# A change to a kernel

A Trainium2 kernel in Tile for eight cores. Each change is traced through the code before it is run; then its result is given, and at the end why.

## The inputs

From the reference program:

~~~python
D_MODEL = 1024
BATCH = 1
SEQ = 512
DEPTH = 2
CTX_LEN = 256
GRID_W = 64
HEAD_DIM = 64
N_Q_HEADS = 8
N_KV_HEADS = 2
Q_PER_KV = N_Q_HEADS // N_KV_HEADS
ATTN_WIDTH = N_Q_HEADS * HEAD_DIM
KV_WIDTH = N_KV_HEADS * HEAD_DIM
WINDOW = 128
Q_BLOCK = 128
ROPE_BASE = 10000.0
ROPE_PAIRS_PER_AXIS = HEAD_DIM // 4
CONV_WIDTH = 256
CONV_K = 3
SSM_WIDTH = 256
SSM_GROUP = 16
SSM_GROUPS = SSM_WIDTH // SSM_GROUP
SSM_STATE = 64
MIX_WIDTH = ATTN_WIDTH + CONV_WIDTH + SSM_WIDTH
IN_WIDTH = ATTN_WIDTH + 2 * KV_WIDTH + 3 * CONV_WIDTH + SSM_WIDTH
D_FF = 4 * D_MODEL
N_MOD = 6
EPS = 1e-6
NEG_INF = -1e30
kernel_name = 'hybrid_dit_parallel_groups'
~~~

The reference program's inputs, by name, type and shape, before any split over the cores:

~~~text
x: bfloat16 [1, 512, 1024]
c: bfloat16 [1, 1024]
ctx: bfloat16 [1, 256, 1024]
c_ctx: bfloat16 [1024]
w_ada: bfloat16 [2, 1024, 6144]
b_ada: bfloat16 [2, 6144]
norm_g: bfloat16 [2, 4, 1024]
w_in: bfloat16 [2, 1024, 1792]
conv_w: bfloat16 [2, 3, 256]
attn_sink: bfloat16 [2, 8]
ssm_lam_re: bfloat16 [2, 2, 16, 64]
ssm_lam_im: bfloat16 [2, 2, 16, 64]
ssm_log_dt: bfloat16 [2, 2, 16]
ssm_b_re: bfloat16 [2, 2, 16, 64, 16]
ssm_b_im: bfloat16 [2, 2, 16, 64, 16]
ssm_c_re: bfloat16 [2, 2, 16, 16, 64]
ssm_c_im: bfloat16 [2, 2, 16, 16, 64]
ssm_d: bfloat16 [2, 256]
w_glu: bfloat16 [2, 256, 256]
b_glu: bfloat16 [2, 256]
w_out: bfloat16 [2, 1024, 1024]
w_mlp_in: bfloat16 [2, 1024, 4096]
w_mlp_out: bfloat16 [2, 4096, 1024]
~~~

## The kernel

This version passes the check below. Parts that the changes do not touch are left out, as marked.

~~~python
import contextlib
import numpy as np
import ml_dtypes
import concourse.bass as bass
from concourse import mybir
A = mybir.AluOpType
AF = mybir.ActivationFunctionType
AX = mybir.AxisListType
BF = mybir.dt.bfloat16
F32 = mybir.dt.float32
RG = [list(range(8))]
ALL = ("core_a", "core_b", "hbm")
EPS = 1e-6
TWO_PI = 6.283184
MAGIC = 12582912.0
def input_shard_spec():
    return {
        "x": (None, ALL, None),
        "ctx": (None, ALL, None),
        "c": (None, ALL),
        "c_ctx": (ALL,),
        "w_ada": (None, ALL, None),
        "conv_w": (None, None, ALL),
        "attn_sink": (None, ALL),
        "ssm_lam_re": (None, None, ALL, None),
        "ssm_lam_im": (None, None, ALL, None),
        "ssm_log_dt": (None, None, ALL),
        "ssm_b_re": (None, None, ALL, None, None),
        "ssm_b_im": (None, None, ALL, None, None),
        "ssm_c_re": (None, None, ALL, None, None),
        "ssm_c_im": (None, None, ALL, None, None),
        "ssm_d": (None, ALL),
        "w_mlp_in": (None, None, ALL),
        "w_mlp_out": (None, ALL, None),
    }
def _constants():
    bf = ml_dtypes.bfloat16
    eye = np.eye(128, dtype=np.float32)
    out = {}
    out["ident"] = eye.astype(bf)
    a = np.arange(128)
    up = np.where(a[None, :] >= a[:, None], 0.0, -1e30)
    lo = np.where(a[None, :] <= a[:, None], 0.0, -1e30)
    out["mask"] = np.stack([up, lo], 1).astype(bf)
    perm = np.zeros((128, 128), np.float32)
    for d in range(128):
        b = d % 32
        pair = d + 16 if b < 16 else d - 16
        perm[pair, d] = 1.0
    out["perm"] = perm.astype(bf)
    t = np.arange(512)
    freqs = 10000.0 ** (-np.arange(16, dtype=np.float32) / 16)
    cos = np.zeros((128, 512), np.float32)
    sin = np.zeros((128, 512), np.float32)
    for d in range(128):
        e = d % 64
        pos = (t // 64) if e < 32 else (t % 64)
        ang = pos.astype(np.float32) * freqs[e % 16]
        cos[d] = np.cos(ang)
        sin[d] = np.sin(ang) * (-1.0 if (e % 32) < 16 else 1.0)
    out["rope"] = np.stack([cos, sin], 1).astype(bf)
    selu = np.zeros((128, 2, 240), np.float32)
    for g in range(2):
        for i in range(16):
            selu[96 + 16 * g + i, g, 112 + i] = 1.0
    out["selu"] = selu.astype(bf)
    sely = np.zeros((128, 2, 8, 32), np.float32)
    for g in range(2):
        for j in range(8):
            for i in range(16):
                sely[16 * j + i, g, j, 16 * g + i] = 1.0
    out["sely"] = sely.astype(bf)
    brev = np.zeros((128, 128), np.float32)
    for j in range(8):
        for i in range(16):
            brev[16 * (7 - j) + i, 16 * j + i] = 1.0
    out["brev"] = brev.astype(bf)
    jj = np.zeros((128, 2, 9), np.float32)
    jj[:] = np.arange(9)
    out["jpow"] = jj
    rc = np.zeros((128, 2, 96), np.float32)
    rc[:, 0, :] = np.arange(96)
    rc[:, 1, :] = 95 - np.arange(96)
    out["rotc"] = rc
    return out
def kernel(tc, ins, outs):
    nc = tc.nc
    out = outs[0]
    V, S, G, T = nc.vector, nc.scalar, nc.gpsimd, nc.tensor
    pid = nc.sync.partition_id()
    kvh = nc.sync.snap(pid >> 2)
    def tt(o, a, b, op=A.mult, eng=None):
        (eng or V).tensor_tensor(out=o, in0=a, in1=b, op=op)
    def ts(o, a, s1, op0, s2=None, op1=None, eng=None):
        if op1 is None:
            (eng or V).tensor_scalar(out=o, in0=a, scalar1=s1, scalar2=None, op0=op0)
        else:
            (eng or V).tensor_scalar(out=o, in0=a, scalar1=s1, scalar2=s2, op0=op0, op1=op1)
    def act(o, a, f, **k):
        S.activation(out=o, in_=a, func=f, **k)
    def mm(o, l, r, start, stop):
        T.matmul(out=o, lhsT=l, rhs=r, start=start, stop=stop)
    with tc.sbuf_pool(name="cst", bufs=1) as cst, tc.sbuf_pool(name="wk", bufs=1) as wk, tc.sbuf_pool(
        name="rot", bufs=2
    ) as rot, tc.psum_pool(name="ps", bufs=8) as pp, contextlib.ExitStack() as stk:
        stk.enter_context(tc.manual_schedule())
        uid = [0]
        def sb(shape, dt, name, pool=None, tag=None):
            return (pool or wk).tile(shape, dt, name=name, tag=tag or name)
        def psum(dt=F32):
            uid[0] += 1
            return pp.tile([128, 512 if dt == F32 else 1024], dt, name="ps%d" % uid[0], tag="ps")
        con = {}
        S.preload_act_table_set("natural_log_exp_and_others")
        def const(name, q=None, tl=None):
            arr = CONST[name]
            h = nc.inline_tensor(arr, name="c_" + name)
            tl = tl or sb(list(arr.shape), BF if arr.dtype != np.float32 else F32, "k_" + name, cst)
            (q or nc.sync).dma_start(out=tl[:], in_=h[:])
            con[name] = tl
            return tl
        CONST = _constants()
        def load(o, i, q=None):
            (q or nc.sync).dma_start(out=o, in_=i)
        crow = sb([2, 128], BF, "crow")
        load(crow[0:1, :], ins["c"][:, :])
        load(crow[1:2, :], ins["c_ctx"][:].unsqueeze(0))
        ident = const("ident", nc.scalar)
        wada = [[sb([128, n], BF, "wada%d_%d" % (l, i), tag="wada%d" % i) for i, n in enumerate((2048, 4096))] for l in range(2)]
        def load_ada(l, i, step=2048):
            lo, n = (0, 2048) if i == 0 else (2048, 4096)
            for q in range(0, n, step):
                load(wada[l][i][:, q : q + step], ins["w_ada"][l, :, lo + q : lo + q + step])
        load_ada(0, 0, 1024)
        xt = sb([96, 1024], BF, "xt")
        load(xt[0:64, :], ins["x"][0])
        load(xt[64:96, :], ins["ctx"][0])
        dtr = sb([4, 2], BF, "dtr")
        load(dtr[:], ins["ssm_log_dt"].rearrange("l d g -> (l d) g"), nc.scalar)
        rows2 = sb([72, 128], BF, "rows2")
        load(rows2[0:64, :], ins["norm_g"].rearrange("l i (k p) -> (l i k) p", p=128), nc.scalar)
        load(rows2[64:68, :], ins["ssm_lam_re"].rearrange("l d g n -> (l d) (g n)"), nc.scalar)
        load(rows2[68:72, :], ins["ssm_lam_im"].rearrange("l d g n -> (l d) (g n)"), nc.scalar)
        jpow = const("jpow", nc.scalar)
        rows1 = sb([96, 128], BF, "rows1")
        load(rows1[:], ins["b_ada"].rearrange("l (a b) -> (l a) b", b=128))
        win = [sb([128, 8, 320], BF, "win%d" % l) for l in range(2)]
        def load_win(l):
            wi = ins["w_in"][l].rearrange("(k p) n -> p k n", p=128)
            cols = [(192 + 32 * j, 32, pid * 32 + 768 + 256 * j) for j in range(4)]
            cols += [(0, 64, pid * 64)] + [(64 + 64 * j, 64, kvh * 64 + 512 + 128 * j) for j in range(2)]
            return [
                lambda o=o, n=n, i=i: load(win[l][:, :, o : o + n], wi[:, :, bass.ds(i, n)]) for o, n, i in cols
            ]
        winp0 = load_win(0)
        for f in winp0:
            f()
        braw = [sb([128, 4, 16], BF, "braw%d" % r) for r in range(2)]
        craw = [sb([128, 64], BF, "craw%d" % r) for r in range(2)]
        cn = ("ssm_c_re", "ssm_c_im")
        for r in range(2):
            load(craw[r][:], ins[cn[r]].rearrange("l d g i n -> (l d g i) n"))
        dr = sb([4, 16], BF, "dr")
        load(dr[:], ins["ssm_d"].rearrange("l (g i) -> (l g) i", g=2))
        cwr = sb([6, 32], BF, "cwr")
        load(cwr[:], ins["conv_w"].rearrange("l t c -> (l t) c"))
        snk = sb([1, 2], BF, "snk")
        load(snk[:], ins["attn_sink"].rearrange("l o -> o l"))
        for r, bn in enumerate(("ssm_b_re", "ssm_b_im")):
            load(braw[r][:], ins[bn].rearrange("l d g n i -> (g n) (l d) i"))
        wglu = [sb([128, 8, 256], BF, "wglu%d" % l, tag="wglu") for l in range(2)]
        bglu = [sb([128, 256], BF, "bglu%d" % l, tag="bglu") for l in range(2)]
        wout = [sb([128, 8, 1024], BF, "wout%d" % l, tag="wout") for l in range(2)]
        w1 = [sb([128, 8, 512], BF, "w1_%d" % l, tag="w1") for l in range(2)]
        w2 = [sb([128, 4, 1024], BF, "w2_%d" % l, tag="w2") for l in range(2)]
        def load_glu(l):
            load(wglu[l][96:128], ins["w_glu"][l].rearrange("(r p) n -> p r n", p=32))
            load(bglu[l][96:97, :], ins["b_glu"][l].unsqueeze(0))
        def load_out(l):
            for h in range(2):
                rs = slice(4 * h, 4 * h + 4)
                for p0, n, c0 in ((0, 64, 0), (64, 32, 512), (96, 32, 768)):
                    load(
                        wout[l][p0 : p0 + n, rs],
                        ins["w_out"][l, c0 + 4 * n * h : c0 + 4 * n * h + 4 * n, :].rearrange("(r p) n -> p r n", p=n),
                    )
        def load_mlp1(l):
            v1 = ins["w_mlp_in"][l].rearrange("(k p) n -> p k n", p=128)
            for q in range(0, 8, 2):
                load(w1[l][:, q : q + 2], v1[:, q : q + 2])
        def load_mlp2(l):
            v2 = ins["w_mlp_out"][l].rearrange("(k p) n -> p k n", p=128)
            for q in range(0, 4, 2):
                load(w2[l][:, q : q + 2], v2[:, q : q + 2])
        def gate(dst, src):
            G.tensor_copy(out=dst, in_=src)
        dtx = sb([4, 2, 64], BF, "dtx")
        G.tensor_copy(out=dtx[:], in_=dtr[:].unsqueeze(2).to_broadcast([4, 2, 64]))
        onesd = sb([128, 128], BF, "onesd")
        G.memset(onesd[:], 1.0 / 1024)
        one = sb([128, 128], BF, "one")
        G.memset(one[:], 1.0)
        nident = sb([128, 128], BF, "nident")
        G.tensor_scalar(out=nident[:], in0=ident[:], scalar1=-1.0, scalar2=None, op0=A.mult)
        epsb = sb([128, 1], F32, "epsb")
        G.memset(epsb[:], EPS)
# ... lines 207 to 214 left out
        def warm(n, rhs=None):
            p = psum()
            r = cp[:, 2].rearrange("p r j i -> p (r j i)") if rhs is None else rhs
            for q in range(n):
                mm(p[:, 0 : r.shape[-1]], onesd[:], r, True, True)
        def transpose_rows(src, n, name, dt=F32, m=128):
            p = psum(BF)
            T.transpose(out=p[0:m, 0:n], in_=src, identity=ident[0:n, 0:n])
            o = sb([m, n], dt, name)
            V.tensor_copy(out=o[:], in_=p[0:m, 0:n])
            return o
# ... lines 226 to 237 left out
        def mod_mm(l, i, now=True):
            n = 16 if i == 0 else 32
            p = psum()
            for q in range(n):
                mm(p[:, 2 * q : 2 * q + 2], wada[l][i][:, 128 * q : 128 * q + 128], csil[:], True, True)
            mine = sb([128, n * 2], F32, "modm%d%d" % (l, i))
            def out_():
                act(mine[:], p[:, 0 : 2 * n], AF.Copy)
                return mine
            return out_() if now else out_
        def mod_ag(l, i, mine):
            n = 16 if i == 0 else 32
            every = sb([128, 8, n * 2], F32, "mode%d%d" % (l, i), tag="mode%d" % i)
            with tc.collective(replica_groups=RG, shared_outs=[every[:]], sems=1, stream="mod%d%d" % (l, i)) as ccx:
                (r,) = ccx.sems
                k = ccx.remote_dma_broadcast_einops(every[:], mine[:], remote_sem=r, repeat="R p f -> S p R f")
                ccx.wait_inc(r, k, acquire=[every[:]])
            return every
        def mod_sum(l, i, every):
            m0, m1 = (0, 2) if i == 0 else (2, 6)
            n = (m1 - m0) * 8
            mv = modv[l][:, m0:m1].rearrange("p m k v -> p (m k v)")
            V.tensor_reduce(out=mv, in_=every[:].rearrange("p r f -> p f r"), axis=AX.X, op=A.add)
            mv3 = modv[l][:, m0:m1].rearrange("p m k v -> p (m k) v")
            b0 = 48 * l + 8 * m0
            tt(mv3, mv3, badd[:, b0 : b0 + n].unsqueeze(2).to_broadcast([128, n, 2]), A.add)
# ... lines 264 to 293 left out
        def reduce_turns(o, a, tmp, eng=None):
            ts(tmp, a, MAGIC, A.add, -MAGIC, A.add, eng=eng)
            tt(o, a, tmp, A.subtract, eng=eng)
# ... lines 297 to 319 left out
        def gvec(l, i):
            return r2[:, 32 * l + 8 * i : 32 * l + 8 * i + 8].unsqueeze(2).to_broadcast([128, 8, 2])
        def expand(vec, F, name, dt=BF):
            o = sb([128, 8, F], dt, name, tag=name[:-2])
            G.tensor_copy(out=o[:, :, 0:64], in_=vec[:, :, 0:1].to_broadcast([128, 8, 64]))
            if F > 64:
                G.tensor_copy(out=o[:, :, 64:96], in_=vec[:, :, 1:2].to_broadcast([128, 8, 32]))
            return o
        def scale_col(l, mi, gi, name):
            v = sb([128, 8, 2], F32, name + "v")
            V.scalar_tensor_tensor(out=v[:], in0=modv[l][:, mi], scalar=1.0, in1=gvec(l, gi), op0=A.add, op1=A.mult)
            return v
        def affine_vecs(l, mi, gi, F, name):
            shb = sb([128, 8, 2], BF, "shb" + name, tag="shb" + name[:-2])
            G.tensor_copy(out=shb[:], in_=modv[l][:, mi - 1])
            return expand(scale_col(l, mi, gi, "S" + name)[:], F, "S" + name), shb
        def gate_vec(l, mi, gi, F, name):
            v = sb([128, 8, 2], F32, name + "v")
            tt(v[:], modv[l][:, mi], gvec(l, gi))
            return expand(v[:], F, name)
        def ag_tiles(F, tag):
            return [
                sb([128, 2, 8, 2, F], BF, "ag%s0" % tag, rot, tag="ag0"),
                sb([128, 8, 4, F], BF, "ag%s1" % tag, rot, tag="ag1"),
            ]
        AGP = ((0, 2), (2, 4), (4, 8))
        def ag_piece(ag, q):
            return ag[0][:, q] if q < 2 else ag[1][:]
# ... lines 348 to 365 left out
        ag = ag_tiles(96, "x0")
        with tc.collective(replica_groups=RG, shared_outs=[t[:] for t in ag], sems=3, stream="agx0") as c:
            ns = []
            for q, (k0, k1) in enumerate(AGP):
# ... lines 370 to 378 left out
                ns.append(
                    c.remote_dma_broadcast_einops(
                        ag_piece(ag, q), a0[:, s4], remote_sem=c.sems[q], repeat="R p k f -> S p R k f"
                    )
                )
            for q in range(3):
                c.wait_inc(c.sems[q], ns[q], acquire=[ag_piece(ag, q)])
        cmat = sb([128, 2, 4, 16], F32, "cmat")
        for r in range(2):
# ... lines 388 to 390 left out
        QT = sb([128, 768], BF, "QT")
        KT = sb([128, 768], BF, "KT")
# ... lines 393 to 415 left out
        def rotation(l, eng):
            ls = slice(2 * l, 2 * l + 2)
            tt(
                rang[:, 1, ls],
                phi[:, ls].unsqueeze(2).to_broadcast([128, 2, 96]),
                rotc[:],
                eng=eng,
            )
            ts(rang[:, 0, ls], rang[:, 1, ls], 0.25, A.add, eng=eng)
            if eng is not G:
                turn(l)
        def turn(l):
            ls = slice(2 * l, 2 * l + 2)
            reduce_turns(rang[:, :, ls], rang[:, :, ls], rangt[:, :, ls])
# ... lines 430 to 480 left out
                def P(r, step):
                    v = pw[:, r, ld, :]
                    return v if step > 0 else pw[:, r, ld, ::-1]
# ... lines 484 to 493 left out
                def PB(r):
                    v = pw[:, r, ld, 0:8] if d == 1 else pw[:, r, ld, 7::-1]
                    return v.unsqueeze(2).to_broadcast([128, 8, 16])
# ... lines 497 to 511 left out
        def ssm_matrices(l):
# ... lines 513 to 541 left out
            kd = nc.dram_tensor("kd%d" % l, [64, 240], BF)
# ... lines 543 to 550 left out
        def ssm_flip(l, kmr):
            p = psum()
            mm(p[:, 0:256], brev[:], kmr[:].rearrange("p g c -> p (g c)"), True, True)
            km = sb([128, 2, 128], BF, "km%d" % l)
            act(km[:].rearrange("p g c -> p (g c)"), p[:, 0:256], AF.Copy)
            return km
# ... lines 557 to 570 left out
        def stage(parts, Gx, sc, F, tag, tiles, wn, fill=lambda: None):
# ... lines 572 to 575 left out
            def gated(q):
                tt(mg[:, 4 * q : 4 * q + 4], parts[q], Gx[:, 4 * q : 4 * q + 4, 0:F])
                if q == 0:
                    for sl in (A0, A1):
                        tt(pre[:, 0, sl], mg[:, sl], Sx[:, sl, 0:F])
                        tt(pre[:, 1, sl], h[:, sl, 0:F], Sx[:, sl, 0:F])
# ... lines 582 to 594 left out
            def upd(sl, eng=None, first=True):
                if first:
                    tt(mg[:, sl], mg[:, sl], rs[:, 0:2], eng=eng)
                tt(h[:, sl, 0:F], h[:, sl, 0:F], mg[:, sl], A.add, eng=eng)
            def scl(sl, eng=None):
                tt(a[:, sl], h[:, sl, 0:F], Sx[:, sl, 0:F], eng=eng)
            with tc.collective(
                replica_groups=RG, shared_outs=[t[:] for t in ag], sems=3, stream="ag" + tag
            ) as c:
                ns = []
                def send(q):
                    k0, k1 = AGP[q]
                    ns.append(
                        c.remote_dma_broadcast_einops(
                            ag_piece(ag, q), a[:, k0:k1], remote_sem=c.sems[q], repeat="R p k f -> S p R k f"
                        )
                    )
                def quick(sl):
                    tt(pre[:, 0, sl], pre[:, 0, sl], rs[:, 0:2])
                    tt(a[:, sl], pre[:, 0, sl], pre[:, 1, sl], A.add)
# ... lines 615 to 626 left out
                for q in range(3):
                    c.wait_inc(c.sems[q], ns[q], acquire=[ag_piece(ag, q)])
            if after:
                after()
            rn = sb([128, F], F32, "rn" + tag, tag="rn")
            def finish():
# ... lines 633 to 639 left out
                act(rn[:], rn[:], AF.Exp, scale=-0.5)
                with tc.collective(replica_groups=RG, shared_outs=[rsall[:]], sems=1, stream="rn" + tag) as c:
                    n = c.remote_dma_broadcast_einops(
                        rsall[:], rn[:], remote_sem=c.sems[0], repeat="R p f -> S p R f"
                    )
                    c.wait_inc(c.sems[0], n, acquire=[rsall[:]])
                return rsall
            return ag + [finish, bias, rn]
        def rhs_of(ag, k, lat):
            v = ag[0][:, k // 2, :, k % 2] if k < 4 else ag[1][:, :, k - 4]
            if lat:
                return v[:, :, 0:64]
            return v[:, :, 64:96] if v.shape[-1] > 64 else None
# ... lines 653 to 744 left out
        def mixer(l, ag, F, mid, late, after, post_mix=lambda m: None, mid2=lambda: None):
# ... lines 746 to 784 left out
                def shift(o, p, i, v, r0, r1, scale=None, b=None):
                    n = 512 if v == 0 else 256
                    uid[0] += 1
                    t = sb([128, 512], BF, "ev%d" % uid[0], rot, tag="ev")
                    tt(
                        t[r0:r1, 0:n].rearrange("p (s f) -> p s f", s=8),
                        p[r0:r1, 0:n].rearrange("p (s f) -> p s f", s=8),
                        rsall[r0:r1, :, 0:64] if v == 0 else rsall[r0:r1, :, 64:96],
                    )
                    kw = {} if scale is None else {"scale": scale}
                    for dst, a0, a1 in o:
                        act(dst, t[a0:a1, 0:n], AF.Identity, bias=b if b is not None else bias[a0:a1, i, v : v + 1], **kw)
# ... lines 797 to 877 left out
            def fold(i0, i1, b):
                return lambda: tt(smx[:, i0:i1, 0], smx[:, i0:i1, 0], smx[:, i0:i1, b], A.max)
# ... lines 880 to 946 left out
            graw = sb([128, 8, F], BF, "graw%d" % l, tag="graw")
            with tc.collective(replica_groups=RG, shared_outs=[graw[96:128]], sems=1, stream="g%d" % l) as c:
                n = c.remote_dma_broadcast_einops(
                    graw[96:128], gpay[:], remote_sem=c.sems[0], rearrange="R p S f -> S p R f"
                )
                c.wait_inc(c.sems[0], n, acquire=[graw[96:128]])
            after(graw)
            pT = sb([128, 7, 512], BF, "pT%d" % l, tag="hT")
# ... lines 955 to 957 left out
            def pvmm(o, lh, rh, st, sp):
                T.matmul(out=o, lhsT=lh, rhs=rh, start=st, stop=sp, skip_group_check=True)
# ... lines 960 to 966 left out
            def flush(keep):
                while len(todo) > keep:
                    todo.pop(0)()
            def glu():
                pz = psum()
                for r in range(8):
                    mm(pz[0:F, 0:256], graw[96:128, r], wglu[l][96:128, r], r == 0, False)
                mm(pz[0:F, 0:256], one[96:97, 0:F], bglu[l][96:97, :], False, True)
                def clamp():
                    zs = sb([96, 256], F32, "zs")
                    ts(zs[0:F], pz[0:F, 0:256], -43.0, A.max)
                    return zs
                return clamp
            def glu_act(zs):
                zg = sb([96, 256], BF, "zg")
                act(zs[0:F], zs[0:F], AF.Exp, scale=-1.0)
                act(zs[0:F], zs[0:F], AF.Ln, bias=oneb[0:F])
                act(zg[0:F], zs[0:F], AF.Exp, scale=-1.0)
                return zg
# ... lines 986 to 996 left out
                    def f():
                        for t, v in enumerate((0, 1, 6)):
                            mm(poc[:, 0:256], va[:, v], pcx[:, t], t == 0, t == 2)
# ... lines 1000 to 1050 left out
            warm(2)
            with tc.collective(replica_groups=RG, shared_outs=[mix[0:96]], sems=1, stream="m%d" % l) as c:
                n = c.remote_dma_broadcast_einops(
                    mix[0:96], pay[:], remote_sem=c.sems[0], rearrange="R p S f -> S p R f"
                )
                c.wait_inc(c.sems[0], n, acquire=[mix[0:96]])
            tt(
                mix[96:128],
# ... lines 1059 to 1071 left out
        def mlp(l, ag, F, mid, pre=lambda r: None, gap=lambda: None):
# ... lines 1073 to 1087 left out
                        skip_group_check=True,
                    )
            for k in range(4):
                for m in range(4):
                    up(k, m, "lc")
                if k == 1:
                    rsall = ag[2]()
                    pre(ag[4])
            bias = ag[3]
            sqs = []
            def flush_sq():
                while sqs:
                    sqs.pop(0)()
            def lat_out(m):
                rl = sb([128, 512], BF, "rl%d" % m, rot, tag="rl")
                tt(
                    rl[:].rearrange("p (s f) -> p s f", s=8),
                    pl[m][:].rearrange("p (s f) -> p s f", s=8),
                    rsall[:, :, 0:64],
                )
                flush_sq()
                act(rl[:], rl[:], AF.Relu, bias=bias[:, m, 0:1])
                if m == 1:
                    act(hT[:, m, 0:512], rl[:], AF.Square)
                else:
                    sqs.append(lambda: tt(hT[:, m, 0:512], rl[:], rl[:]))
            def ctx_out(h2):
                rl = sb([128, 2, 256], BF, "rc%d" % h2, rot, tag="ev")
                tt(
                    rl[:].rearrange("p m (s f) -> p m s f", s=8),
                    pc[h2][:].rearrange("p (m s f) -> p m s f", m=2, s=8),
                    rsall[:, :, 64:96].unsqueeze(1).to_broadcast([128, 2, 8, 32]),
                )
                for m in range(2):
                    act(rl[:, m], rl[:, m], AF.Relu, bias=bias[:, 2 * h2 + m, 1:2])
                tt(hT[:, 2 * h2 : 2 * h2 + 2, 512:768], rl[:], rl[:], eng=G)
            for m, which in ((0, "lc"), (1, "cl")) + (((2, "c"), (3, "c")) if full else ()) + ((2, "l"), (3, "l")):
                for wh in which:
                    for k in range(4, 8):
                        up(k, m, wh)
                    if wh == "l":
                        lat_out(m)
                    elif m % 2 == 1 and full:
                        ctx_out(m // 2)
            flush_sq()
            fin = mid()
            nch = 4
            src = [sb([128, 8, 2, F], BF, "rs%d_%d" % (l, q), tag="rs%d" % q) for q in range(nch)]
            rcv2 = [sb([128, 2, 8, 2, F], BF, "rr%d_%d" % (l, q), rot, tag="ag%d" % q) for q in range(2)]
            rcv = [rcv2[q // 2][:, q % 2] for q in range(nch)]
            with tc.collective(
                replica_groups=RG, shared_outs=[r[:] for r in rcv2], sems=nch, stream="rs%d" % l
            ) as c:
                for q in range(nch):
                    tiles = []
                    for m in range(2):
                        ch = 128 * (2 * q + m)
                        tiles.append((psum(), ch, m, 0, 512))
                    if full:
                        for m in range(2):
                            ch = 128 * (2 * q + m)
                            tiles.append((psum(), ch, m, 512, 768))
                    for ks in (range(3), range(3, 4)) if q == 0 else (range(4),):
                        for p, ch, m, t0, t1 in tiles:
                            for k in ks:
                                mm(p[:, 0 : t1 - t0], w2[l][:, k, ch : ch + 128], hT[:, k, t0:t1], k == 0, k == 3)
                    for p, ch, m, t0, t1 in tiles:
                        pv = p[:, 0 : t1 - t0].rearrange("p (s f) -> p s f", s=8)
                        if t0 == 0:
                            V.tensor_copy(out=src[q][:, :, m, 0:64], in_=pv)
                        else:
                            act(src[q][:, :, m, 64:96], pv, AF.Copy)
                    n = c.remote_dma_broadcast_einops(
                        rcv[q], src[q][:], remote_sem=c.sems[q], rearrange="R p S m f -> S p R m f"
                    )
                    if q == 1:
                        fin()
                for q in range(nch):
                    c.wait_inc(c.sems[q], n, acquire=[rcv[q]])
            parts_ps = [psum(), psum()]
            for q in range(nch):
                if q == nch - 2:
                    gap()
                for r in range(8):
                    mm(
                        parts_ps[q // 2][:, 2 * F * (q % 2) : 2 * F * (q % 2) + 2 * F],
                        ident[:],
                        rcv[q][:, r].rearrange("p m f -> p (m f)"),
                        r == 0,
                        r == 7,
                    )
            return [p[:, 0 : 4 * F].rearrange("p (m f) -> p m f", m=4) for p in parts_ps]
        dcol = sb([128, 4], F32, "dcol")
        def mid0():
            ssmm[0] = ssm_matrices(0)
            pdc = psum(BF)
            T.transpose(out=pdc[:, 0:4], in_=dxx[:].rearrange("p a b -> p (a b)"), identity=ident[0:4, 0:4])
            act(dcol[:], pdc[:, 0:4], AF.Copy)
            load_glu(0)
            load_out(0)
            load_ada(1, 0)
        m01 = []
        vec = {}
        def late0():
            out_ = mod_mm(0, 1, False)
            return lambda: m01.append(mod_ag(0, 1, out_()))
        def after0(graw):
            gate(wada[1][1][96:97, 0:1], graw[96:97, 0, 0:1])
            load_ada(1, 1)
            mod_sum(0, 1, m01[0])
            vec["G1"] = gate_vec(0, 2, 1, 96, "G1_0")
            vec["S2"] = affine_vecs(0, 4, 2, 96, "2_0")
            vec["G2"] = gate_vec(0, 5, 3, 96, "G2_0")
        mods = []
        def mtiles(l):
            return [lambda k, m=m: w1[l][:, k, 128 * m : 128 * m + 128] for m in range(4)]
        def fill0():
            mm_ = [mod_mm(1, i) for i in range(2)]
            return lambda: mods.extend(mod_ag(1, i, mm_[i]) for i in range(2))
        def mid02():
            turn(0)
            act(rcs[:, :, 0:2], rang[:, :, 0:2], AF.Sin, scale=TWO_PI)
        def post_mix0(mix):
            gate(w1[0][0:1, 0, 0:1], mix[0:1, 0, 0:1])
            load_mlp1(0)
            load_mlp2(0)
        parts = mixer(0, ag, 96, mid0, late0, after0, post_mix0, mid02)
        ag = stage(parts, vec["G1"], vec["S2"], 96, "m0", mtiles(0), 8, fill0)
        def pre1(rn):
            gate(wglu[1][96:97, 0, 0:1], rn[96:97, 0:1])
            load_glu(1)
            load_out(1)
            for f in load_win(1):
                f()
            S.preload_act_table_set("silu_and_others")
            rotation(1, V)
            act(rcs[:, :, 2:4], rang[:, :, 2:4], AF.Sin, scale=TWO_PI)
            S.preload_act_table_set("natural_log_exp_and_others")
            state_tables(1)
        def mid1():
            mod_sum(1, 0, mods[0])
            mod_sum(1, 1, mods[1])
            vec["S1b"] = affine_vecs(1, 1, 0, 96, "1_1")
            vec["G1b"] = gate_vec(1, 2, 1, 64, "G1_1")
            vec["S2b"] = affine_vecs(1, 4, 2, 64, "2_1")
            return nop
        nop = lambda: None
        parts = mlp(0, ag, 96, mid1, pre1)
        load_mlp1(1)
        load_mlp2(1)
        def fill1():
            ssmm[1] = ssm_matrices(1)
        xt1 = [lambda k, o=o: win[1][:, k, o : o + 128] for o in (192, 0, 64, 128)]
        ag = stage(parts, vec["G2"], vec["S1b"], 96, "x1", xt1, 6, fill1)
        G2b = gate_vec(1, 5, 3, 64, "G2_1")
        parts = mixer(1, ag, 64, nop, nop, lambda g: None)
        ag = stage(parts, vec["G1b"], vec["S2b"], 64, "m1", mtiles(1), 6)
        hbf = sb([128, 8, 64], BF, "hbf")
        hrow = sb([64, 2, 512], BF, "hrow")
        def cast():
            G.tensor_copy(out=hbf[:], in_=h[:, :, 0:64])
            return nop
        def residual_rows():
            pf = psum(BF)
            for k in range(8):
                T.transpose(out=pf[0:64, 128 * k : 128 * k + 128], in_=hbf[:, k], identity=ident[:])
            for q in range(2):
                V.tensor_copy(out=hrow[:, q], in_=pf[0:64, 512 * q : 512 * q + 512])
        parts = mlp(1, ag, 64, cast, gap=residual_rows)
        sqf = sb([128, 8, 64], BF, "sqf", tag="sq")
        mgb = sb([128, 8, 64], BF, "mgb", tag="a")
        fin = sb([64, 2, 512], BF, "fin")
        pfs = [psum(BF), psum(BF)]
        for q in range(2):
            k4 = slice(4 * q, 4 * q + 4)
            act(sqf[:, k4], parts[q], AF.Square)
            tt(mgb[:, k4], parts[q], G2b[:, k4, 0:64])
        pst = psum()
        for q in range(2):
            for k in range(4 * q, 4 * q + 4):
                mm(pst[0:64, 0:1], sqf[:, k], onesd[:, 0:1], k == 0, k == 7)
            if q == 0:
                for k in range(4):
                    T.transpose(out=pfs[0][0:64, 128 * k : 128 * k + 128], in_=mgb[:, k], identity=ident[:])
        for k in range(4):
            T.transpose(out=pfs[1][0:64, 128 * k : 128 * k + 128], in_=mgb[:, 4 + k], identity=ident[:])
        rsc = sb([64, 2], F32, "rsc")
        act(rsc[:, 0:1], pst[0:64, 0:1], AF.Ln, bias=epsb[0:64])
        act(rsc[:, 1:2], rsc[:, 0:1], AF.Exp, scale=-0.5)
        allf = [sb([64, 8, 512], BF, "allf%d" % q, tag=("wout", "w1")[q]) for q in range(2)]
        with tc.collective(replica_groups=RG, shared_outs=[f[:] for f in allf], sems=2, stream="out") as c:
            for q in range(2):
                V.scalar_tensor_tensor(
                    out=fin[:, q],
                    in0=pfs[q][0:64, 0:512],
                    scalar=rsc[:, 1:2],
                    in1=hrow[:, q],
                    op0=A.mult,
                    op1=A.add,
                )
                n = c.remote_dma_broadcast_einops(
                    allf[q][:], fin[:, q], remote_sem=c.sems[q], repeat="R p f -> S p R f"
                )
            for q in range(2):
                c.wait_inc(c.sems[q], n, acquire=[allf[q][:]])
        for q in range(2):
            nc.sync.dma_start(
                out=out[0].rearrange("(r p) n -> p r n", p=64)[:, :, 512 * q : 512 * q + 512], in_=allf[q][:]
            )
~~~

## The check

Each version is built for the chip and then run in the instruction-level simulator with its race detector on. The run must end, and the outputs must be finite and agree with the reference within bounds. A version can fail by a data race, a semaphore race, a deadlock, NaN or inf, wrong values, a read of memory that it has not written, or a refusal by the build. The simulator fills memory that was never written with NaN and refuses most reads of bytes that still belong to an earlier tile. Tile gives a tile its slot at its first write; tiles of one tag take their slots in the order in which the code first writes them, while other ready work may be reordered; a deadlock over slots is found when the kernel is built.

## Change 1, to the kernel above

~~~diff
--- before.py
+++ after.py
@@ -3,6 +3,7 @@
 import ml_dtypes
 import concourse.bass as bass
 from concourse import mybir
+from concourse.libnrt import PhysicalAddress, get_dma_mask_from_physical, logical_to_physical_core_id
 A = mybir.AluOpType
 AF = mybir.ActivationFunctionType
 AX = mybir.AxisListType
@@ -1285,11 +1286,26 @@
                     op0=A.mult,
                     op1=A.add,
                 )
-                n = c.remote_dma_broadcast_einops(
-                    allf[q][:], fin[:, q], remote_sem=c.sems[q], repeat="R p f -> S p R f"
-                )
-            for q in range(2):
-                c.wait_inc(c.sems[q], n, acquire=[allf[q][:]])
+            for arm in tc.SwitchCoreId([mybir.EngineType.Pool]):
+                r = arm.logical % 8
+                src = int(arm) % 128
+                chip = [
+                    logical_to_physical_core_id(arm.logical - r + i, arm.node_id_4, trn_type="TRN2") for i in range(8)
+                ]
+                pa = PhysicalAddress.from_phys(chip[0])
+                for q in range(2):
+                    c.remote_dma(
+                        allf[q][:, r],
+                        fin[:, q],
+                        remote_sem=c.sems[q],
+                        pid=pa.pnc,
+                        routing_id=pa.rid,
+                        dma_engine_mask=get_dma_mask_from_physical(src, chip[0]),
+                    )
+                if r == 0:
+                    n = sum(bin(get_dma_mask_from_physical(p, chip[0])).count("1") for p in chip)
+                    for q in range(2):
+                        c.wait_inc(c.sems[q], n, acquire=[allf[q][:]])
         for q in range(2):
             nc.sync.dma_start(
                 out=out[0].rearrange("(r p) n -> p r n", p=64)[:, :, 512 * q : 512 * q + 512], in_=allf[q][:]
~~~

### Trace

1. The diff has two hunks.
   - Hunk 1 adds an import: `PhysicalAddress`, `get_dma_mask_from_physical`, `logical_to_physical_core_id`.
   - Hunk 2, in the last collective (`stream="out"`, `sems=2`), removes the two `remote_dma_broadcast_einops` calls and the two waits that every core ran. It adds a per-core branch on Pool. Each core sends `fin[:, q]` into `allf[q][:, r]` at the core of `chip[0]`, and only the arm with `r == 0` waits. Tiles touched are `fin`, `allf[0]` (tag `wout`), `allf[1]` (tag `w1`) and semaphores `c.sems[0..1]`. The output DMAs after the block are unchanged.

2. Names. The import binds the three names used. `r`, `src`, `chip` and `pa` are set in each arm before use. The outer `src` of `mlp` is a local of that function, so it is not shadowed harmfully. `n` is assigned in the `r == 0` arm and read only there. No name is used before it is set.

3. Shapes. `fin` is `[64, 2, 512]`, so `fin[:, q]` is `[64, 512]`. `allf[q]` is `[64, 8, 512]`, so `allf[q][:, r]` is `[64, 512]` too. Each partition's row is 512 bf16 = 1024 contiguous bytes. For r = 0 the destination starts at byte 0 of the row, for r = 4 at byte 4096, for r = 7 at byte 7168. The eight blocks are disjoint and fill 8192 bytes per partition. On the receiving core the gather covers the whole tile, with the same layout that `repeat="R p f -> S p R f"` gave.

4. Is the new source ordered after its writer? `fin[:, q]` is written by `V.scalar_tensor_tensor(out=fin[:, q], ...)` in the preceding loop, for q = 0 and then q = 1. The sends stand after both, and Tile tracks the read of `fin` and puts a wait between VectorE and Pool. Any overlap of q = 0 with the second VectorE instruction that the sends lose costs time only. `fin` sits in SBUF, where a DMA may read it; the PSUM operand `pfs[q]` stays with VectorE.

5. Does the count on core 0 match what arrives? `n` adds the set bits of `get_dma_mask_from_physical(p, chip[0])` over all eight senders. Each sender uses the mask made from its own `src` and the same `chip[0]`. If one send raises the remote semaphore once per engine in its mask, the eight sends for q = 0 total exactly `n` on `c.sems[0]`, and those for q = 1 total `n` on `c.sems[1]`. The two values of q use different semaphores, so one transfer's early increments cannot fill the other's wait. The Trainium skill, on its DMA page, says an intermediate value does not show which bytes have landed; here the full sum is awaited. How `c.remote_dma` counts increments is not printed, nor is `int(arm) % 128` shown to equal the physical id that `chip` holds; no fault follows from printed lines.

6. Could core 0's landing zone still be in use when a peer writes it? `shared_outs=[f[:] for f in allf]` is kept over all eight cores in `RG`, so the collective still announces both buffers. On core 0 the last readers of the slots' previous tiles, `wout[1]` and `w1[1]`, are the matmuls of the second layer's mixer and MLP, issued earlier. The `shared_outs` declaration is what orders that reuse, and it did not change.

7. On core 0 the read is covered: `c.wait_inc(c.sems[q], n, acquire=[allf[q][:]])` runs in its arm for q = 0 and 1, and the output DMA depends on `allf[q]`. The wait is on Pool while the DMA is issued on sync, so a cross-engine wait is needed there; the acquire names the tile.

8. Now the other seven cores. For r = 1 the arm sends `fin[:, 0]` and `fin[:, 1]` to the core of `chip[0]`; `if r == 0` is false and no wait is issued. For r = 4 and r = 7 it is the same. Who writes `allf` in the SBUF of core 1? The old broadcast from every core filled it; the broadcast is removed. No send has a `pid` other than `pa.pnc`, and `pa` is built from `chip[0]` alone. So no engine and no peer writes a byte of `allf[0]` or `allf[1]` on cores 1 to 7.

9. Does anything keep those cores from reading it? The closing loop is outside both the branch and the collective: `nc.sync.dma_start(out=..., in_=allf[q][:])` for q = 0 and 1. It has no test of the core id, so all eight cores run it, and each reads 64 partitions × 8192 bytes from each tile. On core 1 the read of `allf[0]` falls in the slot of tag `wout`.

10. What lies in that slot? `load_out(1)` wrote `wout[1]`, `[128, 8, 1024]` bf16, 16384 bytes per partition: partitions 0 to 63 get `w_out` rows in all eight r. So the first 8192 bytes of partitions 0 to 63 hold layer 1's output weights. `allf[1]` takes the slot of `w1[1]`, `[128, 8, 512]`, exactly 8192 bytes per partition, full of MLP weights. The read under the name `allf` therefore meets bytes of an earlier tile, never written under the new one.

11. Could the declaration as a shared output make them count as written? It permits remote writers and reserves the tile, but it delivers no data; `acquire` follows a completed wait, and cores 1 to 7 have none. If the read were let through, their `out` would hold weights. That would matter only if outputs of cores other than 0 are compared, which no printed line settles.

12. Can the missing wait cause a hang? Cores 1 to 7 wait for nothing, and core 0 waits for eight sends that each core makes unconditionally. No cycle is seen in these lines.

13. Weighing. Core 0's gather appears sound. On cores 1 to 7 the final DMA reads `allf` tiles that nobody writes, in slots last filled by `wout[1]` and `w1[1]`; this happens on every schedule. The simulator is expected to refuse that read. Less likely are a build refusal over the uneven waits across arms, a final result taken from core 0 alone with the stale read tolerated, and wrong values on the other cores. The forecast is a read of another tile's data.

Verdict before the run: it reads memory that it has not written, or goes out of bounds (chance of passing: 27 in 100).

### Result

The version read memory that it had not written, or went out of bounds.

~~~text
concourse.bass_interp.WorkerFailure: Worker process crashed during simulation: 2 (exit code 1), 3 (exit code 1), 4 (exit code 1), 5 (exit code 1), 6 (exit code 1), 7 (exit code 1), 8 (exit code 1)
Worker 2 raised RuntimeError: Attempt to read data for sbuf tensor allf0_2377 (id: 274) accessed memory that's potentially conflicting with
- wout1_163 (line 110, id: 31)
(The other workers' errors are in this exception's `raised`, and on stderr.)
~~~

## Trying a fix

Steps 8 to 10 found this fault. Workers 2 to 8 are the seven cores outside `chip[0]`; worker 2's `allf0_2377` (id 274) is the unwritten `allf[0]`, and `wout1_163` (id 31) the earlier tile in its slot. The closing reads belong only on the receiving core.

~~~diff
--- before.py
+++ after.py
@@ -1307,6 +1307,8 @@
                     for q in range(2):
                         c.wait_inc(c.sems[q], n, acquire=[allf[q][:]])
-        for q in range(2):
-            nc.sync.dma_start(
-                out=out[0].rearrange("(r p) n -> p r n", p=64)[:, :, 512 * q : 512 * q + 512], in_=allf[q][:]
-            )
+        for arm in tc.SwitchCoreId([mybir.EngineType.Pool]):
+            if arm.logical % 8 == 0:
+                for q in range(2):
+                    G.dma_start(
+                        out=out[0].rearrange("(r p) n -> p r n", p=64)[:, :, 512 * q : 512 * q + 512], in_=allf[q][:]
+                    )
~~~

Only the core that receives all eight blocks now reads `allf`, and its two DMAs come after the join, so they wait for the largest announced count. Pool issues them because the switch names Pool. Cores 1 to 7 leave `out` unwritten, so the check fails if it compares every core's output. A wrong count from the masks could also show now. The first risk weighs most. Chance of passing: 62 in 100.

The patched version passed the check.

The run confirms that the fault is gone with the closing reads on the receiver alone, and that the check accepts `out` left unstored on cores 1 to 7; the patched version was not run on a chip. The patch cures the fault and keeps the gather, the sends and the masks. It adds no order between cores. It gives up the stores of seven cores, and moves the two output DMAs from sync to Pool. The run does not show the increment count right on a chip. No other printed read of `allf` needs mending.

## Why change 1 failed

A `dma_start` may read an SBUF tile on a core only where something writes its bytes there under that tile's name; a count, padded at the join or not, brings none. In the passing kernel the broadcast `repeat="R p f -> S p R f"` filled every core's `allf`, which protected the same loop. By the code, the failing version on a chip would have seven cores store leftover weights to `out` (not run).

The trace in hindsight. Steps 8 to 10 decided it, and their byte counts hold: `wout[1]` is 8 × 1024 × 2 = 16384 bytes per partition, `allf[q]` and `w1[1]` are 8 × 512 × 2 = 8192.

Step 7 is false: "The wait is on Pool". `wait_inc` as called here executes nothing; the later read of `allf[q]` on sync carries the wait. Step 12 is false: "Cores 1 to 7 wait for nothing". Their reads after the join wait for the largest count, to which the join pads their arms, so no hang follows. Step 1's "only the arm with `r == 0` waits", step 8's "no wait is issued" as a difference between the arms, and step 11's "`acquire` follows a completed wait, and cores 1 to 7 have none" are false in the same way: here `wait_inc` holds no engine, and `acquire` names the buffers whose later accesses wait.

Step 11's two doubts are settled: `shared_outs` did not make the tiles count as written, and the check passes without stores to `out` on cores 1 to 7. Step 5's doubt about the increment count rests on unprinted code; the patched version keeps those lines and passes. The same read of `allf[1]` in the slot of `w1[1]` is likely refused too, but the printed message does not name it. No second fault was named.

To carry over. When a broadcast is turned into a gather to one core, check that every later read of the destination is restricted to that core, or that something else writes those bytes on the other cores that read them. A count padded at the join lets the other cores proceed but delivers no data.
